# A change to a kernel

A Trainium2 kernel in Tile. Each change is traced through the code before it is run; then its result is given, and at the end why.

## The inputs

From the reference program:

~~~python
D_MODEL = 1024
BATCH = 1
SEQ = 512
DEPTH = 1
MIX_WIDTH = D_MODEL
SSM_WIDTH = MIX_WIDTH // 2
SSM_GROUP = 16
SSM_GROUPS = SSM_WIDTH // SSM_GROUP
SSM_STATE = 64
ATTN_WIDTH = MIX_WIDTH - SSM_WIDTH
HEAD_DIM = 64
N_Q_HEADS = ATTN_WIDTH // HEAD_DIM
N_KV_HEADS = 2
Q_PER_KV = N_Q_HEADS // N_KV_HEADS
KV_WIDTH = N_KV_HEADS * HEAD_DIM
IN_WIDTH = SSM_WIDTH + ATTN_WIDTH + 2 * KV_WIDTH
WINDOW = 128
BLOCK = 128
ROPE_DIM = HEAD_DIM // 4
ROPE_THETA = 500000.0
D_FF = -(-8 * D_MODEL // (3 * 256)) * 256
NORM_EPS = 1e-6
DT_MIN = 1e-3
DT_MAX = 1e-1
MASK_VALUE = -1e30
DEPTH_2 = 2
N_MIXERS = 2
N_ATTN_LAYERS = (DEPTH_2 + 1) // 2
N_HGRN_LAYERS = DEPTH_2 // 2
ATTN_HEAD_DIM = 64
ATTN_HEADS = D_MODEL // ATTN_HEAD_DIM
DILATED_PATTERNS = ((128, 1), (512, 4), (2048, 16))
N_GROUPS = len(DILATED_PATTERNS)
ROPE_THETA_2 = 10000.0
HGRN_EXPAND = 128
HGRN_HEADS = D_MODEL // HGRN_EXPAND
HGRN_DK = HGRN_EXPAND
HGRN_DV = D_MODEL // HGRN_HEADS
HGRN_CHUNK = 64
def setup_inputs(seed=0):
    out = dict(first_inputs(seed))
    for name, value in second_inputs(seed + 1).items():
        if name != "x":
            out[name + "_2"] = value
    return out
def setup_inputs(seed=0):
    import zlib
    import numpy as np
    out = dict(_drawn_inputs(seed))
    spreads = {}
    factors = {'ssm_lambda_re': 200.0,
     'b_glu': 5.164,
     'attn_sinks': 7.005,
     'hgrn_norm_g_2': 67.866,
     'lb_logits_2': 8.0,
     'ssm_lambda_im': 35.104,
     'ssm_log_dt': 40.856,
     'ssm_b_re': 48.376,
     'ssm_b_im': 48.768,
     'ssm_c_re': 48.768,
     'ssm_c_im': 48.928}
    for name, (base, spread) in spreads.items():
        noise = np.random.default_rng([zlib.crc32(name.encode()), seed]).standard_normal(out[name].shape)
        drawn = base * np.exp(spread * noise) if base else spread * noise
        out[name] = __import__('jax').numpy.asarray(drawn.astype(out[name].dtype))
    for name, factor in factors.items():
        out[name] = (out[name] * factor).astype(out[name].dtype)
    return out
~~~

## The kernel

This version passes the check below. Parts that the changes do not touch are left out, as marked.

~~~python
import math
from functools import partial
from contextlib import ExitStack
import numpy as np
import concourse.bass as bass
import concourse.tile as tile
from concourse import mybir
from concourse._compat import with_exitstack
import concourse._compat as _compat
def _warn_once_fixed(msg, *args, **kwargs):
    kwargs.pop("level", None)
_compat.warn_once_per_call_stack = _warn_once_fixed
# ... lines 13 to 20 left out
BF = mybir.dt.bfloat16
I32 = mybir.dt.int32
AF = mybir.ActivationFunctionType
OP = mybir.AluOpType
PSUM = bass.MemoryType.PSUM
S, D = 512, 1024
# ... lines 27 to 30 left out
def _two_pi():
    c1 = 6.28125
# ... lines 33 to 35 left out
def _ka(w, c0, n, k0=0, nk=8):
# ... lines 37 to 67 left out
def _attn_spec():
    def w(a):
        return a["attn_w_in_2"][0].reshape(D, 3, 3, 16, 64)
    def cat(parts, kh):
# ... lines 72 to 114 left out
class Stream:
    AHEAD, STAGE_AHEAD, SLOTS = 4, 2, 6
    def __init__(self, K, labels, dram):
        self.K, self.labels, self.dram = K, labels, dram
# ... lines 119 to 123 left out
            t = self.K.wst.tile([128, CE], F32, name="wst")
# ... lines 125 to 127 left out
    def _split(self):
        i = self.split
        K = self.K
        while self.loaded <= i + self.STAGE_AHEAD:
            self._load()
        if i < len(self.labels):
            t = self.st.pop(i)
            hi = K.wsp.tile([128, CE], FR, name="whi")
            lo = K.wsp.tile([128, CE], FR, name="wlo")
            K.nc.scalar.activation(hi, t, AF.Copy)
# ... lines 138 to 140 left out
    def prefetch(self, upto, oldest):
        while self.split <= min(upto, oldest + self.SLOTS - 1):
# ... lines 143 to 145 left out
    def take(self, *labels, ahead=AHEAD):
        i0, out = self.used, []
        for label in labels:
            i = self.used
            assert self.labels[i] == label, (self.labels[i], label)
            self.prefetch(i + ahead, i0)
            self.used += 1
# ... lines 153 to 160 stand in the diff
    for _ in range(n):
        if gen is not None and next(gen, _END) is _END:
            return None
    return gen
def proj_group0(K, h, add):
    return K.proj_group([("ao", k) for k in range(4)], [h(k) for k in range(4)], add, True, False, bank="mm", lag=2)
class Kern:
    def __init__(self, ctx, tc, ins, labels):
        self.tc, self.nc, self.ins = tc, tc.nc, ins
        e = ctx.enter_context
        self.const = e(tc.tile_pool(name="const", bufs=1))
        self.wst = e(tc.tile_pool(name="wst", bufs=3))
        self.wsp = e(tc.tile_pool(name="wsp", bufs=6))
        self.xp = e(tc.tile_pool(name="xp", bufs=1))
        self.sm = e(tc.tile_pool(name="sm", bufs=6))
        self.gp = e(tc.tile_pool(name="gp", bufs=2))
        self.dr = e(tc.tile_pool(name="dr", bufs=1, space=bass.MemoryType.DRAM))
        self.ps = e(tc.tile_pool(name="ps", bufs=1, space=PSUM))
        self.ws = Stream(self, labels, ins["wstream"])
        nc = self.nc
        self.ident = self.const.tile([128, 128], F32, name="ident")
        nc.gpsimd.dma_start(self.ident, ins["c_ident"])
# ... lines 183 to 186 left out
        self.after = ExitStack()
        self.x = None
        self.xT = None
# ... lines 190 to 197 left out
    def form_a(self, ps, w, t0, t1, xT, nk=8):
        for k in range(nk):
            self.mm3(ps, w[0][:, k, :], w[1][:, k, :], xT[0][:, k, t0:t1], xT[1][:, k, t0:t1], k == 0, k == nk - 1)
# ... lines 201 to 206 left out
    def bcast(self, name, n=D):
        t = self.gp.tile([128, n], F32, name="gb")
        a = self.ins[name]
        self.nc.scalar.dma_start(t, bass.AP(tensor=a.tensor, offset=a.offset, ap=[[0, 128], [1, n]]))
        return t
    def flush(self, n=None):
        while self.pend and (n is None or n > 0):
            self.pend.pop(0)()
            if n is not None:
                n -= 1
    def later(self, gen=None):
        if gen is not None:
            self.lag.append(gen)
# ... lines 220 to 248 left out
    def ln_tail(self, gname, bname, out=None, pool=None):
        K, nc = self, self.nc
# ... lines 251 to 253 left out
        xT = None if out is not None else self.new_xT(pool)
# ... lines 255 to 259 left out
        def norm(tb):
# ... lines 261 to 263 left out
            junk = K.xp.tile([128, D], BF, name="junk")
# ... lines 265 to 298 left out
    def ffn(self, groups, up_tiles, dn_label, hid, add, norm, last_ready=None):
        K = self
        H = {}
        xT = self.xT
# ... lines 303 to 360 left out
        K, nc = self, self.nc
# ... lines 362 to 386 left out
        self.xT = self.xT_next
    def proj_group(self, labels, hT, add, first, last, norm=None, when=0, bank="dn", lag=0):
        K = self
# ... lines 390 to 407 left out
    def attn(self, ctx):
        K, nc, tc = self, self.nc, self.tc
        mm = nc.tensor.matmul
        xT = self.xT
# ... lines 412 to 417 left out
        rot = const("rot", [128, 2, S])
# ... lines 419 to 453 left out
        def qk(hp, g):
# ... lines 455 to 458 left out
            for c in range(2):
# ... lines 460 to 466 left out
                if c:
# ... lines 468 to 470 left out
                    if g:
                        v = [x.rearrange("p c (t m) -> p c t m", t=4) for x in (a, t, s)]
                        tab = [rot[:, i].rearrange("p (m t) -> p t m", t=4)[:, None].to_broadcast([128, 2, 4, 128])
                               for i in range(2)]
                    else:
                        v, tab = [a, t, s], [rot[:, i:i + 1].to_broadcast([128, 2, S]) for i in range(2)]
# ... lines 477 to 490 left out
                v = pool.tile([128, 4, 256], F32, name="v0", bufs=2)
# ... lines 492 to 497 left out
            vn = K.gp.tile([128, 4, 256], F32, name="gb")
# ... lines 499 to 505 left out
        def att(hp):
# ... lines 507 to 518 left out
            A = slice(None)
# ... lines 520 to 564 left out
            c0 = pool.tile([128, 4, 2], F32, name="c0", bufs=2)
# ... lines 566 to 569 left out
            def scale(g, t):
# ... lines 571 to 591 left out
            def pv_(g, t):
                d = PT.pop((g, t))
                for u in range(2):
                    if (g, t, u) == (0, 0, 0):
                        continue
                    for h in range(2):
                        if g:
                            c = slice(2 * t + u, S, 4)
                            v = V12[hp][:, 2 * t + u, (g - 1) * 128 + 64 * h:(g - 1) * 128 + 64 * h + 64]
                        else:
                            c = slice(t * 128, t * 128 + 128)
# ... lines 603 to 607 left out
            scale(*units[0])
            scale(*units[1])
# ... lines 610 to 615 left out
            nc.vector.tensor_copy(c0, pb[:, 0:8].rearrange("p (b h) -> p b h", b=4))
            yield
            for n in range(len(units) + 1):
                if n < len(units):
                    tr(*units[n])
                if n + 2 < len(units):
                    scale(*units[n + 2])
# ... lines 623 to 625 left out
            if hT[0] is None:
                nc.scalar.activation(oT[:, hp, :], po, AF.Copy)
# ... lines 628 to 630 left out
        for hp in range(8):
            for n, _ in enumerate(proj(hp)):
                a = step(a, 1)
            while a is not None:
                a = step(a)
            a = att(hp)
        hT[0] = K.new_xT()
        for hp in range(7):
            if hp == 4:
                a = step(a)
            nc.scalar.activation(hT[0][0][:, hp, :], oT[:, hp, :], AF.Copy)
            nc.vector.tensor_sub(hT[0][1][:, hp, :], oT[:, hp, :], hT[0][0][:, hp, :].bitcast(F32))
        K.x = x = K.xp.tile([128, 4, D], F32, name="x")
# ... lines 644 to 646 left out
        def add(tb, half, ps, first, last):
            if last:
                fns[0](tb, half, ps, False, True, 1.0)
            else:
                xs = x[:, tb, half * 512:half * 512 + 512]
                nc.vector.scalar_tensor_tensor(xs, xs, ALPHA if first else 1.0, ps, op0=OP.mult, op1=OP.add)
        def h(k):
            return hT[0][0][:, k, :], hT[0][1][:, k, :]
        for n, _ in enumerate(proj_group0(K, h, add)):
            a = step(a, 2 if n > 2 else 1)
        while a is not None:
            a = step(a)
        inner.close()
        self.after = ExitStack()
        pr = self.after.enter_context(tc.tile_pool(name="xr0", bufs=1))
        fns.extend(K.ln_tail("ln_mix_g0", "ln_mix_b0", pool=pr))
# ... lines 663 to 671 stand in the diff
            nc.vector.scalar_tensor_tensor(th, k, -c, th, op0=OP.mult, op1=OP.add)
# ... lines 673 to 680 stand in the diff
        V, G, A = nc.vector, nc.gpsimd, nc.scalar
        c_ = ctx.enter_context(tc.tile_pool(name="mixc", bufs=1))
        long = ctx.enter_context(tc.tile_pool(name="mixl", bufs=1))
        qT = long.tile([128, 4, S], F32, name="qT")
        kT = long.tile([128, S], F32, name="kT")
        v = long.tile([128, 4, 128], F32, name="v")
        inner = ExitStack()
        pool = inner.enter_context(tc.tile_pool(name="s5", bufs=1))
        xin = pool.tile([128, 4, D], F32, name="X")
        def get_xin(tb):
            nc.sync.dma_start(xin[:, tb, :], K.ins["x"][tb * 128:(tb + 1) * 128, :])
        def load(name, shape, p=c_, dt=F32, q=nc.sync):
            t = p.tile(shape, dt, name="m_" + name)
            q.dma_start(t, K.ins[name])
            return t
        get_xin(0)
        g_pre = K.bcast("g_pre_mix")
# ... lines 698 to 715 stand in the diff
        sink = load("sinks", [128, 8])
        bglu = load("b_glu", [128, 2, 4])
        gso = load("g_so", [128, 4])
        gao = load("g_ao", [128, 4])
        e16 = c_.tile([128, 16], F32, name="e16")
        V.memset(e16, math.e)
        ones = c_.tile([128, 2], F32, name="ones")
        V.memset(ones, 1.0)
        xT = K.new_xT()
        rr = {}
        def square(tb):
            ss = K.sm.tile([128, 1], F32, name="ss")
            junk = K.xp.tile([128, D], BF, name="junk")
            A.activation(junk, xin[:, tb, :], AF.Square, accum_out=ss)
            rr[tb] = K.rstd(ss, RMS_EPS, 1, 1.0 / D)
        def prenorm(tb):
            V.scalar_tensor_tensor(xin[:, tb, :], xin[:, tb, :], rr[tb][:, 0:1], g_pre, op0=OP.mult, op1=OP.mult)
# ... lines 733 to 738 left out
        dt = c_.tile([128, 16], F32, name="dt")
        G.tensor_tensor(dt, e16, prm[:, 2], op=OP.pow)
        th = c_.tile([128, 48], F32, name="th")
        cs = c_.tile([128, 2, 48], F32, name="cs")
        posf = c_.tile([128, 4], F32, name="posf")
        lr = c_.tile([128, 16], F32, name="lr")
        li = prm[:, 1]
        t16 = [c_.tile([128, 16], F32, name=f"t16_{i}") for i in range(4)]
        mag = c_.tile([128, 16], F32, name="mag")
        G.tensor_scalar(lr, prm[:, 0], -1e-4, 0.0, op0=OP.min, op1=OP.add)
        G.tensor_mul(t16[0], lr, dt)
        square(2)
        prenorm(2)
        K.transposes(xin[:, 1, :], xT, 1)
        square(3)
        V.tensor_copy(posf, pos_i)
# ... lines 755 to 764 stand in the diff
        V.tensor_mul(den, lr, lr)
        V.tensor_mul(t16[2], li, li)
        V.tensor_add(den, den, t16[2])
        V.reciprocal(den, den)
        ar = c_.tile([128, 16], F32, name="ar")
        ai = c_.tile([128, 16], F32, name="ai")
        V.tensor_mul(ar, mag, c1)
        V.tensor_mul(ai, mag, s1_)
        am1 = t16[2]
        V.tensor_scalar(am1, ar, -1.0, None, op0=OP.add)
        fr = c_.tile([128, 16], F32, name="fr")
        fi = c_.tile([128, 16], F32, name="fi")
        V.tensor_mul(t16[0], am1, lr)
        V.tensor_mul(t16[3], ai, li)
        V.tensor_mul(fi, ai, lr)
        V.tensor_mul(fr, am1, li)
        V.tensor_add(t16[0], t16[0], t16[3])
        V.tensor_sub(t16[3], fi, fr)
        V.tensor_mul(fr, t16[0], den)
        V.tensor_mul(fi, t16[3], den)
        def cmul(e1, e2, outr, outi, xr, xi, yr, yi, t):
            e1.tensor_mul(t[0], xr, yr)
            e1.tensor_mul(t[1], xi, yi)
            e1.tensor_mul(t[2], xr, yi)
# ... lines 789 to 865 stand in the diff
            A.activation(u, p.rearrange("p (c j) -> p j c", j=4), AF.Copy)
            U[f] = u
        def make_up(f):
            u = U.pop(f)
            p = K.bank("dn", (128, 4, 128))
# ... lines 871 to 874 left out
            A.activation(UP[f], p, AF.Copy)
        def make_Pm(f):
            TP = TPs[f // 2]
            Pm = PM[f] = pool.tile([128, 2, 4, 128], F32, name="Pm", bufs=2)
            for c in range(2):
                p = K.bank("dn", (128, 4, 128))
                for q in range(4):
# ... lines 882 to 888 stand in the diff
        pu = [K.bank("mm" if f < 3 else "dn") for f in range(4)]
        def u_half(f, h):
            K.form_a(pu[f][:, 256 * h:256 * h + 256], wu[f], 256 * h, 256 * h + 256, xT)
# ... lines 892 to 905 stand in the diff
        e = step(e)
        u_half(1, 1)
        K.ws.more(3, 2)
        fin_u(1, pu[1])
        e = step(e)
# ... lines 911 to 913 left out
        e = step(e)
# ... lines 915 to 920 left out
        make_Pm(1)
        make_up(2)
        kbt = pool.tile([128, 2, 4, 128], F32, name="TP")
        kbs = [kbt[:, 0], kbt[:, 1]]
# ... lines 925 to 930 stand in the diff
                    mm(p[:, q, :], Pm[:, c, q, :], up[:, q, :], start=True, stop=True)
            xr, xi = X[:, 0, f], X[:, 1, f]
            fs = slice(4 * f, 4 * f + 4)
            c, s = tC[:, fs], tS[:, fs]
            V.tensor_mul(tmp[2], pi, c)
            V.tensor_mul(tmp[3], pr, s)
            V.tensor_mul(tmp[0], pr, c)
            V.tensor_mul(tmp[1], pi, s)
# ... lines 939 to 947 stand in the diff
            V.tensor_mul(tmp[0], xr, c)
            V.tensor_mul(tmp[1], xi, s)
            V.tensor_sub(xr, tmp[0], tmp[1])
            G.tensor_add(xi, tmp[2], tmp[3])
            yield
        gl, KB = [], {}
        def s5_kb(f):
            CA, f4 = CAs[f // 2], 4 * (f % 2)
            bb = b_in[:, :, 4 * f:4 * f + 4]
            kb = KB[f] = kbs[f % 2]
            p = K.bank("dn", (128, 4, 128))
            for q in range(4):
                for j in range(4):
                    o = p[32 * j:32 * j + 32, q, 32 * j:128]
                    mm(o, bb[:, 0, q], CA[:, 0, f4 + q, 0:4 - j].rearrange("p n h -> p (n h)"), start=True, stop=False)
                    mm(o, bb[:, 1, q], CA[:, 1, f4 + q, 0:4 - j].rearrange("p n h -> p (n h)"), start=False, stop=True)
            for j in range(4):
                A.activation(kb[32 * j:32 * j + 32, :, 32 * j:128], p[32 * j:32 * j + 32, :, 32 * j:128], AF.Copy)
        def s5_y(f):
            CA, f4, kb, up = CAs[f // 2], 4 * (f % 2), KB.pop(f), UP.pop(f)
            p = K.bank("mm", (128, 4, 128))
            xr, xi = X[:, 0, f], X[:, 1, f]
            for q in range(4):
                mm(p[:, q, :], kb[:, q, :], up[:, q, :], start=True, stop=False)
                mm(p[:, q, 1:128], CA[:, 0, f4 + q, 1:5].rearrange("p n h -> p (n h)"), xr[:, q, 0:127], start=False, stop=False)
                mm(p[:, q, 1:128], CA[:, 1, f4 + q, 1:5].rearrange("p n h -> p (n h)"), xi[:, q, 0:127], start=False, stop=True)
            yield
            y = yt = pool.tile([128, 4, 128], F32, name="qk", bufs=3) if f == 0 else tmp[f]
            for q in range(4):
                V.scalar_tensor_tensor(y[:, q, :], up[:, q, :], dch[:, f, q:q + 1], p[:, q, :], op0=OP.mult, op1=OP.add)
            A.activation(yt, y, AF.Gelu_apprx_tanh)
            KB[f] = yt
        def s5_z(f):
            yt = KB.pop(f)
# ... lines 982 to 986 left out
            A.activation(hi, p, AF.Copy)
            V.tensor_sub(lo, p, hi.bitcast(F32))
        def qkv():
            prev = []
            def tr(t):
                c, R = prev[0]
                p = K.bank("mm")
                for tb in range(4):
                    nc.tensor.transpose(p[:, tb * 128:tb * 128 + 128], R[tb // 2][:, tb % 2, t * 128:t * 128 + 128], K.ident)
                if c < 2:
                    A.activation(qT[:, 2 * c + t, :], p, AF.Copy)
                else:
                    V.tensor_copy(kT, p)
            for c in (2, 0, 1):
                w = K.ws.take(*[("q", c, kh) if c < 2 else ("kv", kh) for kh in range(2)])
                w = [(h.rearrange("p (k n) -> p k n", k=4), l.rearrange("p (k n) -> p k n", k=4)) for h, l in w]
                R = {}
                for t2 in range(2):
                    p = K.bank("mm", (128, 2, 256))
                    for u in range(2):
                        tb = 2 * t2 + u
                        cc = slice(tb * 128, tb * 128 + 128)
# ... lines 1009 to 1011 left out
                        if u == 0:
                            yield
                            if prev and t2:
                                for t in range(2 if c == 1 else 1):
                                    tr(t)
                    nh = 4 if c < 2 else 2
                    r = pool.tile([128, 2, 256], F32, name="qk", bufs=3)
                    R[t2] = r
                    A.activation(r[:, :, 0:64 * nh], p[:, :, 0:64 * nh], AF.Copy, scale=0.125 if c < 2 else 1.0)
# ... lines 1021 to 1038 stand in the diff
            tr(0)
            tr(1)
        PP, P2, mask_ = {}, [], []
        def scores(tb):
            P, mask = P2[0][:, tb % 2], mask_[0]
            M, NM, L, E = (c_.tile([128, 8], F32, name=n, bufs=2) for n in ("aM", "aN", "aL", "aE"))
            k0 = 128 if tb == 0 else 0
            cc = slice(tb * 128, tb * 128 + 128)
            for t2 in range(2):
                ps = [K.bank("dn", (128, 2, 256)) for c in range(2)]
                for u in range(2):
                    for c in range(2):
                        r = slice(64 * c, 64 * c + 64)
                        mm(ps[c][:, u, k0:], qT[r, 2 * t2 + u, cc], kT[r, (tb - 1) * 128 + k0:(tb + 1) * 128],
                           start=True, stop=True)
                for c in range(2):
                    for u in range(2):
                        h = 4 * c + 2 * t2 + u
                        V.tensor_tensor_reduce(P[:, h, k0:], ps[c][:, u, k0:], mask[:, k0:], op0=OP.add, op1=OP.max, scale=1.0,
                                               scalar=sink[:, h:h + 1], accum_out=M[:, h:h + 1])
                yield
            V.tensor_scalar(NM, M, -1.0, None, op0=OP.mult)
            V.tensor_sub(E, sink, M)
            A.activation(E, E, AF.Exp)
            for h in range(8):
                A.activation(P[:, h, k0:], P[:, h, k0:], AF.Exp, bias=NM[:, h:h + 1], accum_out=L[:, h:h + 1])
            PP[tb] = (P, L, E)
            yield
        def normalize(tb):
# ... lines 1068 to 1070 left out
            for h in range(8):
                V.tensor_scalar(P[:, h, (tb == 0) * 128:], P[:, h, (tb == 0) * 128:], L[:, h:h + 1], None, op0=OP.mult)
        def values(tb, new_pt):
            P = PP.pop(tb)[0]
# ... lines 1075 to 1078 left out
            for n in range(len(steps) + 1):
                if n < len(steps):
# ... lines 1081 to 1085 left out
                    if c and tb >= 2:
                        A.activation(d, p, AF.Copy)
# ... lines 1088 to 1090 left out
                if n and n % 2 == 0:
                    kb = steps[n - 1][0]
                    ds = [D_.pop(n - 2 + c) for c in range(2)]
                    for t in range(4):
                        for c in range(2):
                            r = slice(64 * c, 64 * c + 64)
# ... lines 1097 to 1099 left out
            A.activation(qT[:, :, tb * 128:tb * 128 + 128], po, AF.Copy)
        def free_u():
            make_up(3)
            mask_.append(pool.tile([128, 4, 128], F32, name="u", bufs=2).rearrange("p a b -> p (a b)")[:, 0:256])
            nc.sync.dma_start(mask_[0], K.ins["c_maskw"])
        def free_xT():
# ... lines 1106 to 1112 stand in the diff
        pts = {}
        def inner_pt(n):
            if n % 2 == 0:
                pts[0] = pool.tile([128, 2, 4, 128], F32, name="Pm", bufs=2)
            return pts[0][:, n % 2]
        parts = {"e": e, "qkv": qkv(), "CA0": make_CA(0), "CA1": make_CA(1)}
# ... lines 1119 to 1122 left out
        calls = {"u": free_u, "xT": free_xT, "tab": free_tables}
# ... lines 1124 to 1127 left out
        def run(order):
            for t in order.split():
                if t in calls:
                    calls[t]()
                else:
                    step(parts[t])
        run(_MIX_INNER)
# ... lines 1135 to 1140 left out
        def out_tile(k, y, g):
            A.activation(hT[0][:, k, :], y, AF.Copy, scale=g)
            V.scalar_tensor_tensor(hT[1][:, k, :], y, g, hT[0][:, k, :].bitcast(F32), op0=OP.mult, op1=OP.subtract)
            if k == 0:
                A.activation(sq, y, AF.Square)
            else:
                s1 = pool2.tile([128, S], F32, name="s1", bufs=1)
                A.activation(s1, y, AF.Square)
                G.tensor_add(sq, sq, s1)
        def row_rstd(tbs, parts):
            p = K.bank("mm")
            for i, tb in enumerate(tbs):
                for k in range(4):
                    for n, t in enumerate(parts):
# ... lines 1155 to 1160 left out
            return {tb: r[:, i:i + 1] for i, tb in enumerate(tbs)}
        def glu():
            for f in range(4):
# ... lines 1164 to 1167 left out
                for z in range(2):
                    p = K.bank("mm")
                    K.form_a(p, (h[:, :, z, :], l[:, :, z, :]), 0, S, gl, 4)
                    pz.append(p)
                    yield
                s = pool2.tile([128, S], F32, name="sig", bufs=1)
                A.activation(s, pz[1], AF.Sigmoid, bias=bglu[:, 1, f:f + 1])
                V.scalar_tensor_tensor(s, pz[0], bglu[:, 0, f:f + 1], s, op0=OP.add, op1=OP.mult)
# ... lines 1176 to 1192 left out
        K.x = acc = K.xp.tile([128, 4, D], F32, name="x")
# ... lines 1194 to 1207 left out
        def norm(tb):
# ... lines 1209 to 1211 left out
            junk = K.xp.tile([128, D], BF, name="junk")
# ... lines 1213 to 1218 left out
            junk = K.xp.tile([128, D], BF, name="junk")
# ... lines 1220 to 1238 left out
        for _ in K.proj_group([("wo", k) for k in range(4, 8)], [h(k) for k in range(4, 8)], add, True, False):
            pass
        tail_x[0] = K.new_xT()
        for _ in K.proj_group([("wo", k) for k in range(4)], [h(k) for k in range(4)], add, False, True, norm, 1):
            pass
        self.xT = tail_x[0]
        self.mix_close = inner
    def lower_bounds(self):
        K, nc = self, self.nc
# ... lines 1248 to 1265 left out
    def hgrn(self, ctx):
        K, nc, tc = self, self.nc, self.tc
        mm = nc.tensor.matmul
        xT = self.xT
# ... lines 1270 to 1289 left out
        SG, SM, QD, V = {}, {}, {}, {}
# ... lines 1291 to 1346 left out
        def gla(pr):
            hs = (2 * pr, 2 * pr + 1)
            v = V.pop(pr)
            KD, KD2, DEC, A, KT, ST, ON = {}, {}, {}, {}, {}, {}, {}
# ... lines 1351 to 1402 left out
            for h in hs:
# ... lines 1404 to 1414 left out
                junk = K.xp.tile([128, D], BF, name="junk")
# ... lines 1416 to 1448 left out
        for n, _ in enumerate(K.proj_group([("ho", k) for k in range(4)], [h(k) for k in range(4)], add, True, False)):
# ... lines 1450 to 1453 left out
        for _ in K.proj_group([("ho", k) for k in range(4, 8)], [h(k) for k in range(4, 8)], add, False, True, fns[1]):
            pass
        inner.close()
        self.xT = self.xT_next
    def ffn1(self, ctx):
        K, nc = self, self.nc
# ... lines 1460 to 1481 left out
        def norm(tb):
            o = acc[:, tb, :]
            ss = K.sm.tile([128, 1], F32, name="ss")
            junk = K.xp.tile([128, D], BF, name="junk")
# ... lines 1486 to 1491 left out
            K.pend.append(lambda: K.transposes(x[:, tb, :], xT, tb))
        self.ffn(ffn1_groups(), lambda j: [("gate", j), ("upp", j)], lambda j: ("dn1", j), hid, add, norm, ready)
        self.xT = self.xT_next
@with_exitstack
def body(ctx, tc, ins, labels, out, stages):
    K = Kern(ctx, tc, ins, labels)
    ctx.enter_context(tc.manual_schedule())
    nc = tc.nc
    if stages[0] != "mix":
        K.x = K.xp.tile([128, 4, D], F32, name="x")
        for tb in range(4):
            nc.sync.dma_start(K.x[:, tb, :], ins["x"][tb * 128:(tb + 1) * 128, :])
    for n, st in enumerate(stages):
# ... lines 1505 to 1530 left out
def layout(a, stages):
    a = {k: np.asarray(v) for k, v in a.items()}
    d = {"x": np.ascontiguousarray(a["x"][0])}
    spec = stream_spec(stages)
    d["wstream"] = np.stack([np.ascontiguousarray(f(a)) for _, f in spec]).reshape(len(spec), 128, CE)
    d["c_ident"] = np.eye(128, dtype=np.float32)
    inv = (np.float32(10000.0) ** (-np.arange(32, dtype=np.float32) * np.float32(2.0 / 64))).astype(np.float32)
    ang = (np.arange(S, dtype=np.float32)[:, None] * inv[None]).astype(np.float64)
    c, s = np.cos(ang).astype(np.float32), np.sin(ang).astype(np.float32)
    tab = np.stack([np.concatenate([c, c], 1), np.concatenate([-s, s], 1)])
    d["c_rot"] = np.ascontiguousarray(np.tile(tab.transpose(2, 0, 1), (2, 1, 1)))
    i, j = np.arange(128)[:, None], np.arange(128)[None]
    no = np.float32(-1e30)
    d["c_mask0"] = np.concatenate([np.where(j >= i, 0, no), np.where(j <= i, 0, no)], 1).astype(np.float32)
    d["c_mask1"] = np.where(j <= i, 0, no).astype(np.float32)
    d["c_mask2"] = np.where((j <= i) & ((i - j) % 4 == 0), 0, no).astype(np.float32)
    d["c_back"] = np.ascontiguousarray(np.stack([j == 4 * (i % 32) + r for r in range(4)], 1).astype(np.float32))
    d["c_blk"] = (i // 32 == np.arange(4)[None]).astype(np.float32)
    d["c_causal64"] = ((i <= j) & (i // 64 == j // 64)).astype(np.float32)
    d["hgrn_g"] = np.ascontiguousarray(a["hgrn_norm_g_2"][0].reshape(8, 128).T)
    d["lb_logits"] = np.ascontiguousarray(a["lb_logits_2"].reshape(2, 8, 128).transpose(2, 0, 1))
    kj = np.arange(256)[None]
    rel = i + 128 - kj
# ... lines 1554 to 1559 stand in the diff
        return t.reshape(16, 2, 64).transpose(1, 2, 0).reshape(128, 16)
# ... lines 1561 to 1574 stand in the diff
    d["g_ao"] = np.ascontiguousarray(a["g_attn_out"][0].reshape(8, 64)[QHEADS].reshape(4, 128).T)
    for n in ("g_pre_mix", "g_post_mix", "g_pre_ffn", "g_post_ffn"):
        d[n] = np.ascontiguousarray(a[n][0])
    for i in range(2):
        for n in ("ln_mix", "ln_ffn"):
            for k in "gb":
                d[f"{n}_{k}{i}"] = np.ascontiguousarray(a[f"{n}_{k}_2"][i])
    return d, [l for l, _ in spec]
def kernel(**inputs):
    import concourse.bacc as _bacc
    from concourse.bass_utils import run_bass_kernel_spmd as _run
    arrays, labels = layout(inputs, STAGES)
    nc = _bacc.Bacc("TRN2", target_bir_lowering=False, num_devices=1)
    ins = {n: nc.dram_tensor(f"in_{n}", v.shape, mybir.dt.from_np(v.dtype), kind="ExternalInput").ap()
           for n, v in arrays.items()}
    out = nc.dram_tensor("out_0", (S, D), F32, kind="ExternalOutput").ap()
    with tile.TileContext(nc) as tc:
        body(tc, ins, labels, out, STAGES)
    r = _run(nc, [{f"in_{n}": v for n, v in arrays.items()}], core_ids=[0])
    return np.asarray(r.results[0]["out_0"]).reshape(1, S, D)
~~~

## The check

Each version is built for the chip and then run in the instruction-level simulator with its race detector on. The run must end, and the outputs must be finite and agree with the reference within bounds. A version can fail by a data race, a semaphore race, a deadlock, NaN or inf, wrong values, a read of memory that it has not written, or a refusal by the build. The simulator fills memory that was never written with NaN and refuses most reads of bytes that still belong to an earlier tile. Tile gives a tile its slot at its first write; tiles of one tag take their slots in the order in which the code first writes them, while other ready work may be reordered; a deadlock over slots is found when the kernel is built.

## Change 1, to the kernel above

~~~diff
--- before.py
+++ after.py
@@ -153,8 +153,8 @@
             out.append(self.hl.pop(i))
         return out
 _END = object()
-_MIX_INNER = """e e CA0 e u qkv in0 qkv qkv in0 qkv in0 in1 qkv CA0 qkv in1 qkv Pm2 qkv CA0 CA0 in1 Pm3 qkv qkv qkv in2 in2
-CA0 qkv xT in2 in3 kb0 qkv in3 sc0 qkv y0 CA1 sc1 sc0 CA1 CA1 sc0 sc1 in3 kb1 sc1 n0 tab v0 CA1 v0 n1 CA1 v0
+_MIX_INNER = """e CA0 e CA0 e u qkv CA0 in0 qkv qkv in0 qkv in0 in1 qkv qkv in1 qkv Pm2 qkv in1 Pm3 qkv qkv qkv in2 in2
+qkv xT in2 in3 kb0 qkv in3 sc0 qkv CA1 y0 sc1 sc0 CA1 sc0 sc1 in3 kb1 sc1 CA1 n0 tab v0 v0 n1 v0
 y1 kb2 v0 kb3 v1 y0 y1 y2 v1 v1 z0 z1 y2 v1 y3 y3 sc2 v1 v1 z2 sc2 sc2 sc3 sc3 sc3 n2 z3"""
 _MIX_OUTER = """v2 glu v2 v2 o0 glu o1 n3 v2 o0 v2 v2 v3 o1 glu v3 glu v3 glu v3 glu glu o2 v3 v3 o2 o3 o3 glu glu"""
 def step(gen, n=1):
@@ -663,9 +663,8 @@
         for _ in K.proj_group([("ao", k) for k in range(4, 8)], [h(k) for k in range(4, 8)], add, False, True, fns[1]):
             pass
         self.xT = self.xT_next
-    def angles(self, pool, th, n, cos, sin):
+    def angles(self, k, th, outs):
         K, nc = self, self.nc
-        k = pool.tile([128, n], F32, name="ang_k")
         nc.vector.tensor_scalar(k, th, 1.0 / (2 * math.pi), 12582912.0, op0=OP.mult, op1=OP.add)
         nc.vector.tensor_scalar(k, k, -12582912.0, None, op0=OP.add)
         for c in _TWO_PI:
@@ -673,8 +672,9 @@
         nc.vector.tensor_scalar(th, th, 3.1415925, -3.1415925, op0=OP.min, op1=OP.max)
         nc.vector.scalar_tensor_tensor(k, th, -1.0, th, op0=OP.mult, op1=OP.max)
         nc.vector.tensor_scalar(k, k, -1.0, math.pi / 2, op0=OP.mult, op1=OP.add)
-        nc.scalar.activation(sin, th, AF.Sin)
-        nc.scalar.activation(cos, k, AF.Sin)
+        for s, cos, sin in outs:
+            nc.scalar.activation(sin, th[s], AF.Sin)
+            nc.scalar.activation(cos, k[s], AF.Sin)
     def mix(self, ctx):
         K, nc, tc = self, self.nc, self.tc
         mm = nc.tensor.matmul
@@ -698,18 +698,25 @@
         prm = load("s5_par", [128, 3, 16], q=A)
         pos_i = load("positions", [128, 4], dt=I32, q=G)
         inv = load("c_inv8", [128, 8], q=G)
+        mult = load("c_mult", [128, 19], q=G)
         get_xin(1)
         K.ws._load()
         get_xin(2)
         get_xin(3)
         K.ws._load()
         K.ws._load()
-        b_in = load("s5_b", [128, 2, 16, 32], pool)
-        CAs, CI = [pool.tile([128, 2, 8, 5, 32], F32, name="CA")], {}
-        def get_c(h, q):
-            t = CI[h] = pool.tile([128, 2, 8, 32], F32, name="qk", bufs=3)
-            q.dma_start(t, K.ins["s5_c"][:, :, 8 * h:8 * h + 8])
-        get_c(0, nc.sync)
+        tmp = [pool.tile([128, 4, 128], F32, name=f"wt{i}") for i in range(4)]
+        b_raw, t1, t2 = (tmp[i].rearrange("p a (b h) -> p (a b) h", h=16).rearrange("p (c q) h -> p c q h", c=2)
+                         for i in (2, 0, 1))
+        nc.sync.dma_start(b_raw, K.ins["s5_b"])
+        c_raw = {0: pool.tile([128, 2, 8, 16], F32, name="qk", bufs=3)}
+        nc.sync.dma_start(c_raw[0], K.ins["s5_c"][:, :, 0:8])
+        b_in = pool.tile([128, 2, 16, 32], F32, name="bb")
+        CAs = [pool.tile([128, 2, 8, 5, 32], F32, name="CA")]
+        TPs = [pool.tile([128, 2, 8, 4, 32], F32, name="TP")]
+        V.memset(TPs[0], 0.0)
+        V.memset(b_in, 0.0)
+        G.memset(CAs[0], 0.0)
         def wa(*labels, **kw):
             return [[t.rearrange("p (k m) -> p k m", k=8) for t in w] for w in K.ws.take(*labels, **kw)]
         dch = load("s5_d", [128, 4, 4])
@@ -755,10 +762,22 @@
         V.tensor_mul(th[:, 16:48].rearrange("p (t e) -> p t e", t=4), posf[:, :, None].to_broadcast([128, 4, 8]),
                      inv[:, None].to_broadcast([128, 4, 8]))
         V.tensor_mul(th[:, 0:16], li, dt)
-        K.angles(c_, th, 48, cs[:, 0], cs[:, 1])
+        K.angles(tmp[3].rearrange("p a b -> p (a b)")[:, 0:48], th, [(slice(None), cs[:, 0], cs[:, 1])])
+        tb2 = K.xp.tile([128, 2, 16, 128], F32, name="x")
+        tC, tS = tb2[:, 0], tb2[:, 1]
+        ph = c_.tile([128, 2, 16, 3], F32, name="ph")
+        th2, k2 = (tmp[i].rearrange("p a b -> p (a b)")[:, 0:304].rearrange("p (g m) -> p g m", m=19) for i in (0, 3))
+        V.tensor_mul(th2, th[:, 0:16, None].to_broadcast([128, 16, 19]), mult[:, None].to_broadcast([128, 16, 19]))
+        K.angles(k2, th2, [((slice(None), slice(None), slice(0, 16)), tC[:, :, 0:16], tS[:, :, 0:16]),
+                           ((slice(None), slice(None), slice(16, 19)), ph[:, 0], ph[:, 1])])
         rc = cs[:, 0, 16:48].rearrange("p (t e) -> p t e", t=4)
         rs = cs[:, 1, 16:48].rearrange("p (t e) -> p t e", t=4)
         c1, s1_ = cs[:, 0, 0:16], cs[:, 1, 0:16]
+        rot = c_.tile([128, 2, 4, 2, 8], F32, name="rot")
+        A.activation(rot[:, 0], rc[:, :, None].to_broadcast([128, 4, 2, 8]), AF.Copy)
+        A.activation(rot[:, 1, :, 0], rs, AF.Copy, scale=-1.0)
+        A.activation(rot[:, 1, :, 1], rs, AF.Copy)
+        rot = rot.rearrange("p i t z e -> p i t (z e)")
         prenorm(3)
         G.tensor_tensor(mag, e16, t16[0], op=OP.pow)
         den = t16[1]
@@ -789,77 +808,64 @@
             e2.tensor_mul(t[3], xi, yr)
             e1.tensor_sub(outr, t[0], t[1])
             e2.tensor_add(outi, t[2], t[3])
-        tb2 = K.xp.tile([128, 2, 16, 128], F32, name="x")
-        tC, tS = tb2[:, 0], tb2[:, 1]
-        e4 = [c_.tile([128, 16], F32, name=f"e4_{i}") for i in range(6)]
-        ph = [[c_.tile([128, 16], F32, name=f"ph{n}_{i}") for i in range(2)] for n in range(2)]
-        cmul(G, G, e4[0], e4[1], c1, s1_, c1, s1_, e4[2:])
-        cmul(G, G, ph[0][0], ph[0][1], e4[0], e4[1], e4[0], e4[1], e4[2:])
         r4 = c_.tile([128, 16], F32, name="r4")
         G.tensor_mul(r4, mag, mag)
         G.tensor_mul(r4, r4, r4)
-        G.memset(tC[:, :, 0:1], 1.0)
-        G.memset(tS[:, :, 0:1], 0.0)
-        tmp = [pool.tile([128, 4, 128], F32, name=f"wt{i}") for i in range(4)]
         def tables():
-            n = 1
-            while n < 128:
-                pr_, pi_ = ph[0]
+            for i, n in enumerate((16, 32, 64)):
                 for o in range(0, n, 32):
                     w = min(n, 32)
-                    bc = [p[:, :, None].to_broadcast([128, 16, w]) for p in (pr_, pi_)]
+                    bc = [ph[:, c, :, i:i + 1].to_broadcast([128, 16, w]) for c in range(2)]
                     t = [t.rearrange("p a b -> p (a b)")[:, 0:16 * w].rearrange("p (g m) -> p g m", g=16) for t in tmp]
-                    cmul(V, G if n > 4 else V, tC[:, :, n + o:n + o + w], tS[:, :, n + o:n + o + w],
+                    cmul(V, G, tC[:, :, n + o:n + o + w], tS[:, :, n + o:n + o + w],
                          tC[:, :, o:o + w], tS[:, :, o:o + w], bc[0], bc[1], t)
-                    if n >= 16:
-                        yield
-                n *= 2
-                if n < 128:
-                    cmul(V, V, ph[1][0], ph[1][1], pr_, pi_, pr_, pi_, e4[2:])
-                    ph.reverse()
-        def b8(t, h):
-            return t[:, None, 8 * h:8 * h + 8, None].to_broadcast([128, 2, 8, 32])
-        TPs = {}
-        def make_TP0():
-            TP = TPs[0] = pool.tile([128, 2, 8, 4, 32], F32, name="TP")
-            t1, t2 = (tmp[i].rearrange("p q (g m) -> p (q g) m", m=32).rearrange("p (c q) m -> p c q m", c=2)
-                      for i in range(2))
+                    yield
+        def make_TP():
+            roll = K.gp.tile([128, 2, 2, 16, 16], F32, name="gb")
+            a = b_raw
             for j in (3, 2, 1, 0):
-                a = b_in[:, :, 0:8] if j == 3 else TP[:, :, :, j + 1]
-                yr, yi = (fr, fi) if j == 3 else (ar, ai)
-                V.tensor_mul(t1, a, b8(yr, 0))
-                V.tensor_mul(t2, a, b8(yi, 0))
-                V.tensor_sub(TP[:, 0, :, j], t1[:, 0], t2[:, 1])
-                V.tensor_add(TP[:, 1, :, j], t1[:, 1], t2[:, 0])
+                yr, yi = (y[:, None, :, None].to_broadcast([128, 2, 16, 16])
+                          for y in ((fr, fi) if j == 3 else (ar, ai)))
+                V.tensor_mul(t1, a, yr)
+                V.tensor_mul(t2, a, yi)
+                a = roll[:, j % 2]
+                V.tensor_sub(a[:, 0], t1[:, 0], t2[:, 1])
+                V.tensor_add(a[:, 1], t1[:, 1], t2[:, 0])
+                for h in range(2):
+                    for g in range(2):
+                        r, c = slice(64 * g, 64 * g + 64), slice(16 * g, 16 * g + 16)
+                        A.activation(TPs[h][r, :, :, j, c], a[r, :, 8 * h:8 * h + 8], AF.Copy)
+                if j == 3:
+                    for g in range(2):
+                        r, c = slice(64 * g, 64 * g + 64), slice(16 * g, 16 * g + 16)
+                        A.activation(b_in[r, :, :, c], a[r], AF.Copy)
                 yield
-            G.tensor_copy(b_in[:, :, 0:8], TP[:, :, :, 3])
-        def make_TP1():
-            TP = TPs[1]
-            for j in (3, 2, 1, 0):
-                a = b_in[:, :, 8:16] if j == 3 else TP[:, :, :, j + 1]
-                yr, yi = (fr, fi) if j == 3 else (ar, ai)
+        cat = pool.tile([128, 8, 16], F32, name="cat")
+        R_tab = []
+        def make_CA(h):
+            q = slice(8 * h, 8 * h + 8)
+            arb, aib = (t[:, q, None].to_broadcast([128, 8, 16]) for t in (ar, ai))
+            d = K.gp.tile([128, 2, 8, 4, 16], F32, name="gb")
+            c0 = c_raw.pop(h)
+            G.tensor_scalar(c0[:, 1], c0[:, 1], -1.0, 0.0, op0=OP.mult, op1=OP.add)
+            for n in range(4):
+                a = d[:, :, :, n - 1] if n else c0
                 for c in range(2):
-                    o = TP[:, c, :, j]
-                    G.tensor_mul(o, a[:, c], b8_(yr, 1))
-                    G.tensor_mul(cat, a[:, 1 - c], b8_(yi, 1))
-                    (G.tensor_add if c else G.tensor_sub)(o, o, cat)
-            G.tensor_copy(b_in[:, :, 8:16], TP[:, :, :, 3])
-        cat = pool.tile([128, 8, 32], F32, name="cat")
-        def b8_(t, h):
-            return t[:, 8 * h:8 * h + 8, None].to_broadcast([128, 8, 32])
-        def make_CA(h):
-            CA = CAs[h]
-            c = CI.pop(h)
-            G.tensor_copy(CA[:, 0, :, 0], c[:, 0])
-            G.tensor_scalar(CA[:, 1, :, 0], c[:, 1], -1.0, 0.0, op0=OP.mult, op1=OP.add)
-            yield
-            for n in range(4):
-                for c in range(2):
-                    o = CA[:, c, :, n + 1]
-                    G.tensor_mul(o, CA[:, c, :, n], b8_(ar, h))
-                    G.tensor_mul(cat, CA[:, 1 - c, :, n], b8_(ai, h))
+                    o = d[:, c, :, n]
+                    G.tensor_mul(o, a[:, c], arb)
+                    G.tensor_mul(cat, a[:, 1 - c], aib)
                     (G.tensor_sub if c else G.tensor_add)(o, o, cat)
-                yield
+                if n % 2:
+                    yield
+            for g in range(2):
+                r, k = slice(64 * g, 64 * g + 64), slice(16 * g, 16 * g + 16)
+                A.activation(CAs[h][r, :, :, 0, k], c0[r], AF.Copy)
+                A.activation(CAs[h].rearrange("p c q n h -> p (c q) n h")[r, :, 1:5, k],
+                             d.rearrange("p c q n h -> p (c q) n h")[r], AF.Copy)
+            if h == 0:
+                R_tab.append(K.gp.tile([128, 2, 4, 128], F32, name="gb"))
+                G.memset(R_tab[0][:, :, :, 0:1], 0.0)
+            yield
         U, UP, PM = {}, {}, {}
         def fin_u(f, p):
             u = pool.tile([128, 4, 128], F32, name="u", bufs=2)
@@ -882,7 +888,7 @@
                     nc.tensor.transpose(p[:, q, :], TP[:, c, 4 * (f % 2) + q].rearrange("p j h -> p (j h)"), K.ident)
                 A.activation(Pm[:, c], p, AF.Copy)
         def early():
-            yield from make_TP0()
+            yield from make_TP()
             yield from tables()
         e = early()
         wu = wa(*[("u", f) for f in range(3)], ahead=0)
@@ -892,14 +898,14 @@
         u_half(0, 0)
         K.transposes(xin[:, 2, :], xT, 2)
         u_half(1, 0)
-        e = step(e)
         K.transposes(xin[:, 3, :], xT, 3)
+        X = pool.tile([128, 2, 4, 4, 128], F32, name="X")
+        G.memset(X[:, :, 2:4], 0.0)
+        TPs.append(X[:, :, 2:4].rearrange("p c f q (j h) -> p c (f q) j h", j=4))
         e = step(e)
         u_half(2, 0)
         e = step(e)
-        X = pool.tile([128, 2, 4, 4, 128], F32, name="X")
-        TPs[1] = X[:, :, 2:4].rearrange("p c f q (j h) -> p c (f q) j h", j=4)
-        make_TP1()
+        e = step(e)
         u_half(0, 1)
         fin_u(0, pu[0])
         K.ws.more(3, 1)
@@ -925,6 +931,9 @@
         G.memset(kbt, 0.0)
         def s5_in(f):
             Pm, up = PM.pop(f), UP[f]
+            R = R_tab[0][:, f % 2]
+            A.activation(R[:, :, 1:128], r4[:, 4 * f:4 * f + 4, None].to_broadcast([128, 4, 127]), AF.Copy)
+            R = R.rearrange("p q m -> p (q m)")
             pr, pi = K.bank("dn", (128, 4, 128)), K.bank("dn", (128, 4, 128))
             for c, p in ((0, pr), (1, pi)):
                 for q in range(4):
@@ -939,9 +948,8 @@
             G.tensor_sub(xi, tmp[2], tmp[3])
             V.tensor_add(xr, tmp[0], tmp[1])
             for y in (xr, xi):
-                for q in range(4):
-                    V.tensor_tensor_scan(y[:, q], r4[:, 4 * f + q:4 * f + q + 1].to_broadcast([128, 128]), y[:, q], 0.0,
-                                         op0=OP.mult, op1=OP.add)
+                y = y.rearrange("p q m -> p (q m)")
+                V.tensor_tensor_scan(y, R, y, 0.0, op0=OP.mult, op1=OP.add)
             yield
             G.tensor_mul(tmp[2], xr, s)
             G.tensor_mul(tmp[3], xi, c)
@@ -1021,18 +1029,14 @@
                     if c == 2:
                         A.activation(v[:, 2 * t2:2 * t2 + 2, :], p[:, :, 128:256], AF.Copy)
                     h = r[:, :, 0:64 * nh].rearrange("p t (h e) -> p t h e", h=nh)
-                    x1, x2 = h[:, :, :, 0:8], h[:, :, :, 8:16]
-                    q4 = K.xp.tile([128, 4, 2, 4, 8], F32, name="junk")
-                    q4 = [q4[:, i, :, 0:nh, :] for i in range(4)]
-                    ts = slice(2 * t2, 2 * t2 + 2)
-                    cb = rc[:, ts, None, :].to_broadcast([128, 2, nh, 8])
-                    sb = rs[:, ts, None, :].to_broadcast([128, 2, nh, 8])
-                    V.tensor_mul(q4[0], x1, cb)
-                    V.tensor_mul(q4[1], x2, sb)
-                    V.tensor_mul(q4[2], x2, cb)
-                    V.tensor_mul(q4[3], x1, sb)
-                    V.tensor_sub(x1, q4[0], q4[1])
-                    V.tensor_add(x2, q4[2], q4[3])
+                    q4 = K.xp.tile([128, 2, 2, 4, 16], F32, name="junk")
+                    q4 = [q4[:, i, :, 0:nh, :] for i in range(2)]
+                    x = h[:, :, :, 0:16]
+                    cb, sb = (rot[:, i, 2 * t2:2 * t2 + 2, None, :].to_broadcast([128, 2, nh, 16]) for i in range(2))
+                    V.tensor_mul(q4[0], x, cb)
+                    V.tensor_mul(q4[1][:, :, :, 0:8], x[:, :, :, 8:16], sb[:, :, :, 0:8])
+                    V.tensor_mul(q4[1][:, :, :, 8:16], x[:, :, :, 0:8], sb[:, :, :, 8:16])
+                    V.tensor_add(x, q4[0], q4[1])
                     yield
                 prev[:] = [(c, R)]
             yield
@@ -1106,7 +1110,9 @@
             P2.append(K.xp.tile([128, 2, 8, 256], F32, name="xh"))
             mo = K.xp.tile([128, 4 * D], F32, name="xl")
             CAs.append(mo[:, 0:2560].rearrange("p (c q n h) -> p c q n h", c=2, n=5, q=8))
-            get_c(1, A)
+            c_raw[1] = mo[:, 2560:2816].rearrange("p (c q h) -> p c q h", c=2, q=8)
+            A.dma_start(c_raw[1], K.ins["s5_c"][:, :, 8:16])
+            G.memset(CAs[1], 0.0)
         def free_tables():
             glt = K.xp.tile([128, 2, 4, S], FR, name="x")
             gl.extend([glt[:, 0], glt[:, 1]])
@@ -1554,6 +1560,8 @@
     d["c_maskw"] = np.where((rel >= 0) & (rel < 128), 0, no).astype(np.float32)
     inv8 = (np.float32(500000.0) ** (-np.arange(8, dtype=np.float32) * np.float32(2.0) / np.float32(16))).astype(np.float32)
     d["c_inv8"] = np.ascontiguousarray(np.broadcast_to(inv8, (128, 8)))
+    d["c_mult"] = np.ascontiguousarray(np.broadcast_to(
+        np.array([4 * m for m in range(16)] + [64, 128, 256], np.float32), (128, 19)))
     d["positions"] = np.ascontiguousarray(a["positions"][0].reshape(4, 128).T)
     d["sinks"] = np.ascontiguousarray(np.broadcast_to(a["attn_sinks"][0], (128, 8)))
     def state(t):
@@ -1561,14 +1569,10 @@
     ldt = np.broadcast_to(a["ssm_log_dt"][0][:, None], (32, 64))
     d["s5_par"] = np.ascontiguousarray(np.stack(
         [state(a["ssm_lambda_re"][0]), state(a["ssm_lambda_im"][0]), state(ldt)], 1))
-    def blocks(t):
-        o = np.zeros((2, 64, 16, 2, 16), np.float32)
-        t = t.reshape(16, 2, 64, 16)
-        for g in range(2):
-            o[g, :, :, g, :] = t[:, g].transpose(1, 0, 2)
-        return o.reshape(128, 16, 32)
-    d["s5_b"] = np.stack([blocks(a["ssm_b_re"][0]), blocks(a["ssm_b_im"][0])], 1)
-    d["s5_c"] = np.stack([blocks(a["ssm_c_re"][0].transpose(0, 2, 1)), blocks(a["ssm_c_im"][0].transpose(0, 2, 1))], 1)
+    def dense(t):
+        return t.reshape(16, 2, 64, 16).transpose(1, 2, 0, 3).reshape(128, 16, 16)
+    d["s5_b"] = np.stack([dense(a["ssm_b_re"][0]), dense(a["ssm_b_im"][0])], 1)
+    d["s5_c"] = np.stack([dense(a["ssm_c_re"][0].transpose(0, 2, 1)), dense(a["ssm_c_im"][0].transpose(0, 2, 1))], 1)
     d["s5_d"] = np.ascontiguousarray(np.tile(a["ssm_d"][0].reshape(4, 4, 32).transpose(2, 0, 1), (4, 1, 1)))
     d["b_glu"] = np.ascontiguousarray(a["b_glu"][0].reshape(2, 4, 128).transpose(2, 0, 1))
     d["g_so"] = np.ascontiguousarray(a["g_ssm_out"][0].reshape(4, 128).T)
~~~

### Trace

1. Hunks in order.
 - `_MIX_INNER`: CA0 runs earlier and three times, CA1 three times.
 - `angles`: takes `k` and a list of outputs.
 - Loads: new `c_mult` [128,19]; `tmp` wt0..wt3 made earlier, with dense `b_raw` in tmp[2], `t1`, `t2` in tmp[0], tmp[1]; dense `c_raw[0]` under tag "qk"; `bb`, "CA", "TP" zeroed.
 - Tables: `tb2` under "x" earlier; `ph` [128,2,16,3], `rot` [128,2,4,2,8]; doubling starts at 16.
 - `make_TP` and `make_CA`: dense recursion in "gb" tiles, ACT copies into blocks; `R_tab` is a "gb" tile too.
 - `X` (tag "X", shared with `xin`) made and zeroed earlier.
 - `s5_in`: one scan of 512 per component.
 - `qkv`: rope with `rot`, "junk" reshaped.
 - `free_xT`: `c_raw[1]` in `mo[:, 2560:2816]`.
 - `layout`: `c_mult`, `dense`.

2. Shapes of the dense load. tmp[2] is [4,128]; "p a (b h)" with h=16 gives 32 rows of 16, then c=2 gives [128,2,16,16]. `dense` gives (128,16,16), stacked on axis 1 to (128,2,16,16). They match. The a stride of 128 equals 8*16, so the (a b) merge is a plain stride. Partition 64g+s holds group g, as the old `blocks` did; its columns sat at 16g, and the copies use `slice(16 * g, 16 * g + 16)` on rows `slice(64 * g, 64 * g + 64)`. The same matrix results, and the memsets supply the zeros.

3. Angles. First call: k is 48 columns of tmp[3], written by the first `tensor_scalar` before any read; `cs[:, 0]` is cos and `cs[:, 1]` sin, as before. Second call: 16*19 = 304 of 512 columns, th2 in tmp[0], k2 in tmp[3]. Does k2 overwrite k while ACT still reads it for the cosine? Both go through the same Tile tile, so the dependency is tracked. `b_raw` sits in tmp[2], untouched here.
 `th` has been reduced in place modulo 2π, and multiples of it stay equivalent because 4m, 64, 128 and 256 are integers. The old `ph[0]` was the fourth power of (c1, s1), i.e. 4θ; at n = 16, 32, 64 it was 64θ, 128θ, 256θ. These are the entries of `c_mult`. Rounding: an error near 2e-7 in θ times about 508 is about 1e-4 rad, and repeated squaring amplifies the starting error by a like factor. m=0 gives sin(π/2) and sin(0), replacing the memsets. Both operands of Sin stay within ±π by the clamp.

4. Generator `e`. `make_TP` yields 4 times. `tables` yields for n=16, n=32, n=64 at o=0, n=64 at o=32: 4. Steps before `run`: one after `TPs.append`, two after `u_half(2, 0)`, then three printed ones: 6. The order string adds three: 9. Step 4 completes TP, step 8 the tables, step 9 ends, all before `in0`. The first step comes after `TPs.append`, so `TPs[1]` exists when j=3 writes it. Lines 915 to 920 are left out, but they come after step 6, when TP is whole.

5. `make_TP` trips. j=3: a=b_raw, result into roll[1]; `b_in` copied from it, the role of the old `TP[:, :, :, 3]`. j=2: reads roll[1], writes roll[0]. j=0: reads roll[1], writes roll[0]. No trip overwrites its input. Tables later reuse tmp[0..3], after `b_raw` had its only reads at j=3. The V products have three free dims, within the three-dimension tensor_tensor layout the Trainium skill gives.

6. `make_CA`. Yields at n=1, n=3 and the end: three. CA0 occurs three times, the third before the first `in0`; CA1 three times, the last before `kb2`. For n=0, a is c0 with its imaginary half negated; d[n] = (a0·ar + a1·ai, a1·ar − a0·ai), as the old CA[n+1]. The copy lands in `1:5`, and c0 in index 0. In CAs[1], c stride 1280 = 8*160, so "(c q)" merges. `mo` uses 2560+256 = 2816 of 4096. `c_raw[1]` is set in `xT`, which precedes the first CA1.

7. Could the two "gb" slots deadlock? First writes in order: g_pre, roll, d0, R_tab, d1. g_pre ends at `prenorm(3)` and roll at j=0, both issued before CA0 starts. d0's last reads are the ACT copies just above the R_tab memset. d1 is first written after the first in3, the last reader of R_tab, and a second slot is free besides. Each release depends only on earlier instructions. Later `bcast` sites in the left-out lines come after these tiles in the order string, as far as printed lines show.

8. Tag "X": `xin` is last read by `K.transposes(xin[:, 3, :], xT, 3)`, printed before the new X tile. The Pool memset waits on that read. TPs[1] covers f=2,3; `in0` and `in1` write f=0,1; Pm2 and Pm3 precede in2. No overlap of lifetimes. Tag "TP": kbt is first written after `make_Pm(1)`, with TPs[0] no longer read.
 Tag "qk": c_raw[0], six r tiles, y0 on three slots. The fourth tile, r of c=0, t2=0, comes after the third CA0; the fourteen qkv steps stand where they stood, so the two r tiles of a previous c are freed by `tr` as before. Closed.

9. The joined scan. R is [4,128] flattened to 512; column 0 of each q is 0 by memset, columns 1 to 127 hold r4[4f+q] by the ACT copy. State at column 0 is 0·state + y, a fresh start equal to the old initial 0.0. R_tab halves alternate by f%2; f=2 rewrites half 0 after the scans of f=0, tracked. `X[:, c, f]` is contiguous, so the flatten is legal. Every element of R is written before the scan.

10. Rope. `rot[:, 0]` = (c,c), `rot[:, 1]` = (−s, s). q4[1] low half = x2·(−s), high half = x1·s; the sum gives x1c − x2s and x2c + x1s. Both products read x before `V.tensor_add(x, ...)`. "junk" stays 256 fp32, 1 KiB.

11. Removed names include `e4`, `b8`, `b8_`, `CI`, `get_c`, `blocks`; no printed line still uses one of these. `cat` halves, the eleven small tiles removed nearly offset the three added, so space does not grow. Compute copies start at partitions 0 and 64, legal starts; Pool ops touch only SBUF.

12. Weighing: no fault was found. The riskiest new access is the single scan across four chains through R, closed by `G.memset(R_tab[0][:, :, :, 0:1], 0.0)`, issued in the third CA0 step before `in0`; next is the "gb" rotation, closed in step 7. The remaining risk lies in left-out lines and rounding. A pass is forecast.

Verdict before the run: it passes the check (chance of passing: 87 in 100).

### Result

The version passed the check. It also gave the right result on a Trainium2 chip.

## Why change 1 passed

A near version deadlocked:

~~~text
DeadlockException: Deadlock detected!
Tile X_124 (needed by I-127, InstMemset from kernel.py::719) is waiting for a slot of tag 'X' (without tag= or offset=, a tile's tag is its name) of pool 's5' (bufs=1); all of that tag's slots are held by X_96.
Tile wst_290 (needed by I-291, InstDMACopy from kernel.py::125) is waiting for a slot of tag 'wst' (without tag= or offset=, a tile's tag is its name) of pool 'wst' (bufs=3); all of that tag's slots are held by wst_107, wst_111, wst_113.
If the tiles on a line above must be live at the same time, raise bufs= for their tag or give some of them another tag.
  line 1598, in kernel: with tile.TileContext(nc) as tc:
~~~

From that version to this one (the hunks that bear on the fault; 10 others are left out):

~~~diff
--- before.py
+++ after.py
@@ -709,14 +710,11 @@
                          for i in (2, 0, 1))
         nc.sync.dma_start(b_raw, K.ins["s5_b"])
-        c_raw = pool.tile([128, 2, 16, 16], F32, name="qk", bufs=3)
-        nc.sync.dma_start(c_raw, K.ins["s5_c"])
+        c_raw = {0: pool.tile([128, 2, 8, 16], F32, name="qk", bufs=3)}
+        nc.sync.dma_start(c_raw[0], K.ins["s5_c"][:, :, 0:8])
         b_in = pool.tile([128, 2, 16, 32], F32, name="bb")
         CAs = [pool.tile([128, 2, 8, 5, 32], F32, name="CA")]
-        X = pool.tile([128, 2, 4, 4, 128], F32, name="X")
-        TPs = [pool.tile([128, 2, 8, 4, 32], F32, name="TP"),
-               X[:, :, 2:4].rearrange("p c f q (j h) -> p c (f q) j h", j=4)]
+        TPs = [pool.tile([128, 2, 8, 4, 32], F32, name="TP")]
         V.memset(TPs[0], 0.0)
-        V.memset(X[:, :, 2:4], 0.0)
-        G.memset(b_in, 0.0)
+        V.memset(b_in, 0.0)
         G.memset(CAs[0], 0.0)
         def wa(*labels, **kw):
@@ -909,8 +899,11 @@
         K.transposes(xin[:, 2, :], xT, 2)
         u_half(1, 0)
-        e = step(e)
         K.transposes(xin[:, 3, :], xT, 3)
+        X = pool.tile([128, 2, 4, 4, 128], F32, name="X")
+        G.memset(X[:, :, 2:4], 0.0)
+        TPs.append(X[:, :, 2:4].rearrange("p c f q (j h) -> p c (f q) j h", j=4))
         e = step(e)
         u_half(2, 0)
+        e = step(e)
         e = step(e)
         u_half(0, 1)
~~~

The easiest break is the early zeroed half of `X`. `xin = pool.tile([128, 4, D], F32, name="X")` and the later `X` share tag "X" in pool "s5" with bufs=1, so the later tile gets a slot only once `xin` has no reader left. In this version `X = pool.tile(...)` and `G.memset(X[:, :, 2:4], 0.0)` stand after `K.transposes(xin[:, 3, :], xT, 3)`, the last printed read of `xin`.

The near version wrote `V.memset(X[:, :, 2:4], 0.0)` beside the loads, ahead of `square`, `prenorm` and the transposes, which all still need `xin`. The message says this: X_124, needed by an InstMemset, waits for the slot held by X_96, which is `xin`, the only earlier tile of that tag in pool "s5". `tc.manual_schedule()` holds the vector queue to the written order, so the `prenorm` work behind the memset cannot run, and `xin` is never released.

The wst_290 line names three held slots, matching the three early `K.ws._load()` calls. It is likely a consequence, since the splits that free them sit behind stalled work. The `c_raw` and `b_in` lines of the printed hunks do not bear on tag "X"; ten more hunks are not printed. The rule comes from the message and from Tile's slot rule: a slot is taken at first write.

The trace in hindsight. The forecast was right. Step 8 decided it: it names the shared "X" tag and closes it with `K.transposes(xin[:, 3, :], xT, 3)` printed before the new tile, which is exactly what the near version lacked. Step 12 ranks the joined scan and the "gb" rotation as riskier, but no run shown tests either by failure.



Recounted: six steps of `e` before `run`, nine in all against eight yields; 14 `qkv` steps; 2816 columns of `mo`; 304 of 512; eleven small tiles removed.

Step 7's later "gb" users and step 4's lines 915 to 920 rest partly on left-out lines. The pass settles the "gb" slots, and the check's bounds accept the rounding of step 3.

To carry over. Under `tc.manual_schedule()`, when a change moves the first write of a tile whose tag has one slot, find the last use of the tile holding that slot and confirm that the new write is issued after it, on every engine whose in-order queue it could block.
